# A change to a kernel

A Trainium2 kernel in raw Bass. Each change is traced through the code before it is run; then its result is given, and at the end why.

## The inputs

From the reference program:

~~~python
D_MODEL = 1024
BATCH = 1
SEQ = 512
DEPTH = 1
N_META = 16
BLOCK = 128
LEAD = BLOCK
FOX_HD = 64
FOX_HEADS = D_MODEL // FOX_HD
FOX_W = FOX_HEADS * FOX_HD
RET_HEADS = 4
RET_DK = D_MODEL // (2 * RET_HEADS)
RET_DV = 2 * RET_DK
RET_QK = RET_HEADS * RET_DK
RET_V = RET_HEADS * RET_DV
D_FF = ((8 * D_MODEL // 3 + 127) // 128) * 128
IN_SIZES = (FOX_W, FOX_W, FOX_W, FOX_HEADS, RET_QK, RET_QK, RET_V, RET_V, D_MODEL, D_MODEL)
N_IN = sum(IN_SIZES)
IN_SPLITS = [int(s) for s in np.cumsum(IN_SIZES)[:-1]]
EPS = 1e-6
GN_EPS = 1e-5
ROPE_BASE = 10000.0
FORGET_BIAS_INIT = 3.0
NEG = -1e30
_first_inputs = first_inputs
_narrow_inputs = first_inputs
CHUNK = 64
EPS_2 = 1e-5
N_BRANCH = 2
GMLP_BLOCK = 128
GMLP_WIDTH = 1024
GMLP_GROUPS = 8
GMLP_GDIM = GMLP_WIDTH // GMLP_GROUPS
SSM_INNER = 2 * D_MODEL
SSM_HEAD_DIM = 64
SSM_HEADS = SSM_INNER // SSM_HEAD_DIM
SSM_GROUPS = 4
SSM_HPG = SSM_HEADS // SSM_GROUPS
SSM_STATE = 128
SSM_CONV = 4
SSM_CHUNK = CHUNK
def setup_inputs(seed=0):
    out = dict(first_inputs(seed))
    for name, value in second_inputs(seed + 1).items():
        if name != "x":
            out[name + "_2"] = value
    for name, value in third_inputs(seed + 2).items():
        if name != "x":
            out[name + "_3"] = value
    return out
def setup_inputs(seed=0):
    import zlib
    import numpy as np
    out = dict(_drawn_inputs(seed))
    spreads = {}
    factors = {}
    for name, (base, spread) in spreads.items():
        noise = np.random.default_rng([zlib.crc32(name.encode()), seed]).standard_normal(out[name].shape)
        drawn = base * np.exp(spread * noise) if base else spread * noise
        out[name] = jnp.asarray(drawn.astype(out[name].dtype))
    for name, factor in factors.items():
        out[name] = (out[name] * factor).astype(out[name].dtype)
    return out
~~~

## The kernel

This version passes the check below. Parts that the changes do not touch are left out, as marked.

~~~python
from contextlib import ExitStack
import numpy as np
import concourse.bass as bass
from concourse import mybir
F32 = mybir.dt.float32
ALU = mybir.AluOpType
ACT = mybir.ActivationFunctionType
AX = mybir.AxisListType
P = 128
T = 512
META = 16
TM = T + META
# ... lines 13 to 27 left out
U_SUMS = W_SUMS + 24 * P
# ... lines 29 to 45 left out
class Own:
    def __init__(self, sem):
        self.sem, self.n, self.eng = Signal(sem, 0), 0, None
    def of(self, eng):
        self.eng = eng
        return self
# ... lines 52 to 55 left out
    def wait(self, n=None):
        self.eng.wait_ge(*self.sem(self.n if n is None else n))
# ... lines 58 to 122 left out
class Kernel:
    def __init__(self, nc, ctx):
        self.nc, self.ctx = nc, ctx
        self.sems = Semaphores(nc, ctx, 146)
        self.own_act, self.own_dve, self.own_pool = (Own(ctx.enter_context(nc.semaphore(f"own_{name}"))) for name in ("act", "dve", "pool"))
# ... lines 128 to 137 left out
    def bank(self, b, width=T, rows=P, at=0):
        return self.ps[0:rows, b * T + at:b * T + at + width]
    def wide(self, b, width, rows=P):
        return self.bank(b, rows=rows) if width == T else self.ps[0:rows, b * T:(b + 2) * T].rearrange("p (h n) -> p h n", n=T)[:, :, 0:HALF]
    def sb(self, ctx, name, width, rows=P):
        return ctx.enter_context(self.nc.sbuf_tensor(name, [rows, width], F32))
def split(ap):
    return ap.rearrange("p (h n) -> p h n", n=HALF)
class TileNorm:
    def __init__(self, K, X, U, gain, eps, made, width=T, bank=6):
        self.K, self.X, self.U, self.gain, self.eps, self.made, self.width, self.first_bank = K, X, U, gain, eps, made, width, bank
        self.acc, self.first_r = self.place(SCRATCH), self.place(SCRATCH + 3 * TM)
        self.sq = [self.place(SCRATCH + TM), self.place(SCRATCH + 2 * TM)]
# ... lines 151 to 164 left out
    def square(self, c):
        return self.sq[c % 2] if c else self.acc
    def prime_act(self, act):
        act.activation(self.K.primed[:, :], self.K.ones[:, 0:1], ACT.Ln)
# ... lines 169 to 174 left out
        act.activation(self.u(c), self.x(c), ACT.Copy, scale=self.gain(c)).then_inc(self.unscaled.h, 1)
# ... lines 176 to 194 left out
    def root_act(self, act):
        K, own = self.K, self.K.own_act.of(act)
        r = self.r() if self.width == T else split(self.r())
        act.wait_ge(*self.summed(1))
        own(act.activation(r, K.wide(self.first_bank, self.width), ACT.Ln, scale=1.0 / D, bias=K.eps[self.eps][:, :]))
        own.wait()
        act.activation(r, r, ACT.Exp, scale=-0.5).then_inc(self.rooted.h, 1)
class ScaledNorm(TileNorm):
# ... lines 203 to 207 left out
    def prime_act(self, act):
        act.activation(self.K.primed[:, :], self.K.ones[:, 0:1], ACT.Ln)
# ... lines 210 to 214 left out
        act.activation(self.u(c), self.x(c), ACT.Copy, scale=self.gain(c)).then_inc(self.unscaled.h, 1)
# ... lines 216 to 235 left out
class DoubleNorm(ScaledNorm):
# ... lines 237 to 251 left out
        K = self.K
# ... lines 253 to 259 left out
        act.activation(self.second_square(c), self.x(c), ACT.Square, scale=self.gain(c)).then_inc(self.squared.h, 1)
        if c == 0:
            act.wait_ge(*self.gained(1))
        act.activation(self.u(c), self.x(c), ACT.Copy, scale=self.K.gains[:, c:c + 1]).then_inc(self.unscaled.h, 1)
# ... lines 264 to 282 left out
    def root_act(self, act):
        K, own, r, second = self.K, self.K.own_act.of(act), self.first_r, self.second_r
        act.wait_ge(*self.summed(1))
        own(act.activation(r, K.bank(6), ACT.Ln, scale=1.0 / D, bias=K.eps[self.eps][:, :]))
        own.wait()
        act.activation(second, r, ACT.Exp, scale=-1.0).then_inc(self.rooted.h, 1)
        act.wait_ge(*self.rooted(1))
        act.activation(r, r, ACT.Exp, scale=-0.5).then_inc(self.rooted.h, 1)
        act.wait_ge(*self.weighed(1))
        own(act.activation(second, second, ACT.Ln, scale=1.0 / D, bias=K.eps[self.second_eps][:, :]))
        own.wait()
        act.activation(second, second, ACT.Exp, scale=-0.5).then_inc(self.rooted.h, 1)
    def scale_dve(self, dve, done):
        K, own, first, second = self.K, self.K.own_dve.of(dve), self.first_r, self.second_r
# ... lines 297 to 307 left out
class FeedForward:
    BANK = {1: 6, 2: 0, 6: 1, 3: 2, 4: 3, 5: 4, 7: 5}
    UP_ORDER, DOWN_ORDER = (1, 2, 3, 6, 5, 7, 4), (1, 2, 6, 5, 7, 3, 4)
    def __init__(self, K, X, U, up, down, norm, width=T, conv=None, out=None):
        self.K, self.X, self.U, self.up, self.down, self.norm, self.width, self.conv, self.out = K, X, U, up, down, norm, width, conv, out
# ... lines 313 to 349 left out
        K = self.K
# ... lines 351 to 366 left out
    def sums_pool(self, pool, plan, k):
        K, own = self.K, self.K.own_pool.of(pool)
# ... lines 369 to 382 left out
    def hidden_sums_pool(self, pool, p):
        own = self.K.own_pool.of(pool)
        (b11, b12), (b21, b22) = ([self.hidden(2 * p + j, k) for k in range(2)] for j in range(2))
        t1, t2, t4 = (self.hidden_sum(i, p) for i in range(3))
        pool.wait_ge(*self.products(2 * p + 2))
        own(pool.tensor_tensor(t1, b12, b11, ALU.subtract))
        own.wait()
        own(pool.tensor_tensor(t2, b22, t1, ALU.subtract))
# ... lines 391 to 407 left out
        K, norm, up = self.K, self.norm, self.up
# ... lines 409 to 426 left out
        K, up = self.K, plan is self.up
# ... lines 428 to 546 left out
    def first_dve(self, dve):
        K, norm = self.K, self.norm
# ... lines 549 to 560 left out
        t1, t2, t4 = (by(self.work(U_SUMS + i * KD // 2 * self.H, KD // 2 * self.H), self.H) for i in range(3))
        dve.wait_ge(*norm.scaled(KD))
        dve.tensor_tensor(t1, b12, b11, ALU.subtract).then_inc(self.half_sums.h, 1)
        dve.wait_ge(*self.half_sums(1))
        dve.tensor_tensor(t2, b22, t1, ALU.subtract).then_inc(self.half_sums.h, 1)
# ... lines 566 to 575 left out
    def five_dve(self, dve, j, at):
        own = self.K.own_dve.of(dve)
# ... lines 578 to 591 left out
    def convolve_dve(self, dve, g):
        K, own = self.K, self.K.own_dve.of(dve)
# ... lines 594 to 601 left out
        before = [own(dve.tensor_scalar(acc[ct], raw[ct], weight[ct][0], vector(K, name_b)(channel[ct]), ALU.mult, ALU.add))
                  for ct in range(2)]
# ... lines 604 to 617 left out
    def down_dve(self, dve, j, c):
        own, at, up = self.K.own_dve.of(dve), 2 * c * TM, self.up.groups
# ... lines 620 to 659 left out
class Halves:
# ... lines 661 to 676 left out
    def first_sums(self, eng, own, p, count):
        b11, b12, b21, b22 = (self.tiles(p, count, j, part) for j in range(2) for part in range(2))
        t1, t2, t4 = (by(self.sum(i, p, count), self.H) for i in range(3))
        own(eng.tensor_tensor(t1, b12, b11, ALU.subtract))
        own.wait()
        own(eng.tensor_tensor(t2, b22, t1, ALU.subtract))
# ... lines 683 to 693 left out
class Sevens:
# ... lines 695 to 697 left out
    def __init__(self, K, plans, banks, sums_at, parts_at, made=None, after=None, by_token=(), made_before=0):
        self.K, self.banks, self.sums_at, self.parts_at, self.made, self.made_before = K, banks, sums_at, parts_at, made, made_before
        self.after, self.by_token = after, by_token
# ... lines 701 to 718 left out
    def bank(self, x):
        return by(self.K.bank(self.banks[x]), self.H)
# ... lines 721 to 728 left out
    def sums_pool(self, pool, n, before_last=lambda: None):
        K, own = self.K, self.K.own_pool.of(pool)
# ... lines 731 to 755 left out
    def token_sums_pool(self, pool, n):
        own = self.K.own_pool.of(pool)
# ... lines 758 to 807 left out
        K = self.K
# ... lines 809 to 867 left out
    def five_into_dve(self, dve, j, c22):
        own = self.K.own_dve.of(dve)
# ... lines 870 to 883 left out
    def held_five_dve(self, dve, j):
        own, p = self.K.own_dve.of(dve), self.parts_at
# ... lines 886 to 900 left out
    def residual_dve(self, dve, j, X, tile, at):
        own, first, H = self.K.own_dve.of(dve), tile * TM, self.H
# ... lines 903 to 927 left out
class FirstMixer:
    def __init__(self, K, d, tables, X, U, plans, scratch, norm):
        self.K, self.d, self.tables, self.X, self.U, self.plans, self.scratch, self.norm = K, d, tables, X, U, plans, scratch, norm
        self.V = lambda name: vector(K, name)
# ... lines 932 to 945 left out
    def places(self):
# ... lines 947 to 951 left out
        self.cos, self.sin, self.t1 = A.put(TM), A.put(TM), A.put(TM)
# ... lines 953 to 963 left out
        self.sq, self.rr = self.ga + D, self.ga + D + 2 * TM
# ... lines 965 to 977 left out
    def take_signals(self):
        K = self.K
        self.s = {name: K.sems.take(n) for name, n in dict(
            line_loaded=32, line_cleared=1, line_scaled=1, line_made=2, line_copied=2, line_stored=16,
            loaded=16 * 4, ret_loaded=16 * 4, cleared=1, turned_meta=1,
            zs=1, ups=1, folded=1, exps=1, logs=1, sums=1, cm_masked=1, cm_made=1, cm_copied=1,
# ... lines 984 to 991 left out
        A, S, tb = self.A, self.s, self.tables
# ... lines 993 to 999 left out
        A, S, tb = self.A, self.s, self.tables
# ... lines 1001 to 1038 left out
    def gpsimd(self, pool):
        A, S, U = self.A, self.s, self.U
# ... lines 1041 to 1061 left out
        own, side, outs = self.K.own_pool.of(pool), self.side, self.outs
# ... lines 1063 to 1095 left out
        A, S = self.A, self.s
# ... lines 1097 to 1103 left out
        S = self.s
# ... lines 1105 to 1120 left out
        K, plan = self.K, self.plans["fox_f"]
# ... lines 1122 to 1132 left out
        K, A, S = self.K, self.A, self.s
# ... lines 1134 to 1136 left out
        pe.matmul(K.bank(2, rows=NSA_HEADS), A(self.bucket, NSA_HEADS, rows), A(self.hot + part * T, T, rows), start=True, stop=True)\
          .then_inc(S["line_made"].h, 1)
    def bias_line_dve(self, dve, part):
        K, A, S = self.K, self.A, self.s
# ... lines 1141 to 1143 left out
        K, A, S = self.K, self.A, self.s
# ... lines 1145 to 1158 left out
        K, S, U, plan = self.K, self.s, self.U, self.plans["fox_k"]
# ... lines 1160 to 1176 left out
    def key_square(self, n):
        return self.A(self.sq + (n % 2) * TM, TM)
# ... lines 1179 to 1181 left out
        K, S = self.K, self.s
# ... lines 1183 to 1188 left out
    def query_squares_pe(self, pe, j):
        K, A, S = self.K, self.A, self.s
        pe.wait_ge(*S["squared"](KD + j + 1))
        pe.wait_ge(*S["rooted"](KD + j))
        for i in range(2):
            last = pe.matmul(K.bank(6 + i), K.head_ones[:, :], A(self.sq + i * T, T), start=True, stop=True)
        last.then_inc(S["summed"].h, 1)
    def query_job_pe(self, pe, j):
        S = self.s
# ... lines 1198 to 1216 left out
        K, A, S, plan = self.K, self.A, self.s, self.plans["fox_v"]
# ... lines 1218 to 1243 left out
        K, A, S = self.K, self.A, self.s
# ... lines 1245 to 1280 left out
        A, S = self.A, self.s
# ... lines 1282 to 1294 left out
        K, A, S = self.K, self.A, self.s
# ... lines 1296 to 1307 left out
        K, A, S = self.K, self.A, self.s
# ... lines 1309 to 1317 left out
        K, A, S = self.K, self.A, self.s
# ... lines 1319 to 1322 left out
        A, S = self.A, self.s
# ... lines 1324 to 1330 left out
        K, A, S = self.K, self.A, self.s
# ... lines 1332 to 1373 left out
        S, plan = self.s, self.plans[name]
# ... lines 1375 to 1377 left out
        before = dict(ret_q=0, ret_k=2)[name]
        return plan.done(at // 2) if at % 2 else S["side"](before + at // 2 + 1)
    def channel_tile_pe(self, pe, name, c, src, stride):
        K, S, plan = self.K, self.s, self.plans[name]
# ... lines 1382 to 1393 left out
        K, S, U = self.K, self.s, self.U
# ... lines 1395 to 1440 left out
        S = self.s
# ... lines 1442 to 1455 left out
        K, A, S = self.K, self.A, self.s
# ... lines 1457 to 1502 left out
        S = self.s
# ... lines 1504 to 1518 left out
    def scalar(self, act):
        K, A, S, V = self.K, self.A, self.s, self.V
        own = K.own_act.of(act)
# ... lines 1522 to 1524 left out
        for n in range(KD):
# ... lines 1526 to 1531 left out
            if n == 2:
                act.wait_ge(*S["folded"](1))
                act.activation(A(self.fa, TM, H), A(self.fa, TM, H), ACT.Exp).then_inc(S["exps"].h, 1)
                act.wait_ge(*S["exps"](1))
                act.activation(A(self.fa, TM, H), A(self.fa, TM, H), ACT.Ln, bias=1.0).then_inc(S["logs"].h, 1)
        self.early.one_act(act, 0)
        self.key_root_act(act, own, KD - 1)
        for j in range(4):
            act.wait_ge(*self.early.read_all(j + 1))
            act.wait_ge(*S["summed"](KD + j))
            act.activation(A(self.sq, 2 * T), A(self.q + 2 * j * T, 2 * T), ACT.Square).then_inc(S["squared"].h, 1)
# ... lines 1543 to 1547 left out
            own(act.activation(r, self.query_sums(), ACT.Ln, scale=1.0 / 64, bias=A(self.eps, 1)))
            own.wait()
            act.activation(r, r, ACT.Exp, scale=-0.5).then_inc(S["rooted"].h, 1)
# ... lines 1551 to 1574 left out
    def key_root_act(self, act, own, n):
        S, r = self.s, self.key_inverse(n)
# ... lines 1577 to 1579 left out
        own(act.activation(split(r), self.key_sums(), ACT.Ln, scale=1.0 / 64, bias=self.A(self.eps, 1)))
        own.wait()
        act.activation(r, r, ACT.Exp, scale=-0.5).then_inc(S["rooted"].h, 1)
    def attention_act(self, act):
        K, A, S = self.K, self.A, self.s
# ... lines 1585 to 1587 left out
        for s in range(n + 8):
# ... lines 1589 to 1599 left out
            if s < n:
# ... lines 1601 to 1603 left out
                act.activation(Ls, Ls, ACT.Exp, scale=-1.0, bias=A(self.stat_min + c, 1), accum_out=A(self.stat_sum + c, 1))\
# ... lines 1605 to 1607 left out
            if s >= PAIR_UNITS:
                if rel == 0:
                    mm = A(self.mm + ((p - 1) % 2) * P, P)
                    act.wait_ge(*S["meta_less"](p))
                    act.activation(mm, mm, ACT.Exp, scale=-1.0).then_inc(S["meta_probs"].h, 1)
# ... lines 1613 to 1626 left out
        K, A = self.K, self.A
# ... lines 1628 to 1644 left out
    def retention_act(self, act):
        K, A, S, V = self.K, self.A, self.s, self.V
        ends = self.late_ends(("one", "open"))
        act.wait_ge(*S["ret_loaded"](16 * 4))
        for h in range(RET_HEADS):
# ... lines 1650 to 1659 left out
            act.activation(A(self.rstd, NT), A(self.rstd, NT), ACT.Sqrt).then_inc(S["rooted_ret"].h, 1)
# ... lines 1661 to 1663 left out
        A, S, V, D = self.A, self.s, self.V, self.side
# ... lines 1665 to 1684 left out
    def vector(self, dve):
        K, A, S, V = self.K, self.A, self.s, self.V
        own = K.own_dve.of(dve)
# ... lines 1688 to 1726 left out
        A, S = self.A, self.s
# ... lines 1728 to 1732 left out
        K, A, S = self.K, self.A, self.s
# ... lines 1734 to 1750 left out
        K, A, S = self.K, self.A, self.s
# ... lines 1752 to 1764 left out
        K, A, S = self.K, self.A, self.s
# ... lines 1766 to 1805 left out
        K, A, S = self.K, self.A, self.s
# ... lines 1807 to 1820 left out
        A, S = self.A, self.s
# ... lines 1822 to 1824 left out
    def total_dve(self, dve, own, p):
        A, S = self.A, self.s
# ... lines 1827 to 1833 left out
        dve.reciprocal(total, total).then_inc(S["shared"].h, 1)
    def tail_dve(self, dve, p):
        A, S = self.A, self.s
# ... lines 1837 to 1840 left out
    def rope_dve(self, dve, own, name, h):
        K, A, S = self.K, self.A, self.s
        place = self.place(name, h)
        out, w, n = (A(self.rq + h * T, T), T, h) if name == "ret_q" else (A(self.rk + h * TM, TM), TM, RET_HEADS + h)
        t1, cos, sin = A(self.t1, w), A(self.cos, w), A(self.sin, w)
# ... lines 1846 to 1849 left out
        for e in range(2):
            own(dve.tensor_tensor(t1[half(1 - e)], out[half(e)], sin[half(e)], ALU.mult))
# ... lines 1852 to 1854 left out
        dve.tensor_tensor(out, out, t1, ALU.add).then_inc(S["roped"].h, 1)
    def retention_dve(self, dve, own):
        K, A, S, V = self.K, self.A, self.s, self.V
# ... lines 1858 to 1861 left out
        for h in range(RET_HEADS):
# ... lines 1863 to 1892 left out
            own(dve.reciprocal(rstd, rstd))
# ... lines 1894 to 1907 left out
        S, D = self.s, self.side
# ... lines 1909 to 1929 left out
        A, S, D = self.A, self.s, self.outs
# ... lines 1931 to 1960 left out
class SecondMixer:
# ... lines 1962 to 1966 left out
        self.K, self.d, self.tables, self.X, self.U, self.plans, self.line, self.norm = K, d, tables, X, U, plans, sums, norm
        self.V = lambda name: vector(K, name)
# ... lines 1969 to 1989 left out
    def places(self):
# ... lines 1991 to 2009 left out
        self.zs, self.sq, self.gacc = self.seg, self.ab, self.ab + 2 * T
# ... lines 2011 to 2013 left out
        K = self.K
# ... lines 2015 to 2023 left out
        A, S, tb, d = self.A, self.s, self.tables, self.d
# ... lines 2025 to 2032 left out
        A, S, d = self.A, self.s, self.d
# ... lines 2034 to 2061 left out
        S = self.s
# ... lines 2063 to 2082 left out
        K, S = self.K, self.s
# ... lines 2084 to 2132 left out
        K, S = self.K, self.s
# ... lines 2134 to 2180 left out
        S = self.s
# ... lines 2182 to 2197 left out
        K, A, S = self.K, self.A, self.s
# ... lines 2199 to 2209 left out
        K, A, S = self.K, self.A, self.s
# ... lines 2211 to 2223 left out
        K, A, S = self.K, self.A, self.s
# ... lines 2225 to 2234 left out
        K, A, S = self.K, self.A, self.s
# ... lines 2236 to 2242 left out
        K, A, S = self.K, self.A, self.s
# ... lines 2244 to 2259 left out
        K, A, S = self.K, self.A, self.s
# ... lines 2261 to 2267 left out
        K, A, S = self.K, self.A, self.s
# ... lines 2269 to 2275 left out
        K, A, S = self.K, self.A, self.s
# ... lines 2277 to 2280 left out
    def gpsimd(self, pool):
        A, S = self.A, self.s
        pool.wait_ge(*self.norm.made(KD))
        pool.memset(A(self.eps, 1), 1e-5).then_inc(S["cleared"].h, 1)
        own, D = self.K.own_pool.of(pool), self.dense
# ... lines 2286 to 2334 left out
    def add_square_pool(self, pool, t):
        A, S = self.A, self.s
# ... lines 2337 to 2341 left out
        pool.tensor_tensor(acc, acc, A(self.sq + (t % 2) * T, T), ALU.add).then_inc(S["added"].h, 1)
    def relative_pool(self, pool, j):
        A, S = self.A, self.s
# ... lines 2345 to 2354 left out
        A, S = self.A, self.s
# ... lines 2356 to 2360 left out
    def scalar(self, act):
        K, A, S, V = self.K, self.A, self.s, self.V
        own = K.own_act.of(act)
# ... lines 2364 to 2366 left out
        act.activation(A(self.small + 2, 1, H), A(self.small + 1, 1, H), ACT.Exp).then_inc(S["rates"].h, 1)
        act.wait_ge(*S["folded"](1))
        dt = A(self.dt, T, H)
        own(act.activation(dt, dt, ACT.Exp))
        own.wait()
        act.activation(dt, dt, ACT.Ln, bias=1.0).then_inc(S["logs"].h, 1)
# ... lines 2373 to 2406 left out
        for j in range(12):
            D.one_act(act, j)
            if j == 1:
                rstd = A(self.rstd, NT * GMLP_GROUPS)
                act.wait_ge(*S["measured"](1))
                own(act.activation(rstd, rstd, ACT.Ln, bias=A(self.eps, 1)))
                own.wait()
                act.activation(rstd, rstd, ACT.Exp, scale=-0.5).then_inc(S["rooted_v"].h, 1)
# ... lines 2415 to 2445 left out
    def token_exps_act(self, act):
        A, S = self.A, self.s
        n = NT * SSM_HEADS
        act.wait_ge(*S["by_token"](1))
        act.activation(A(self.dk, n), A(self.dk, n), ACT.Exp)
        act.activation(A(self.end_n, n), A(self.end_n, n), ACT.Exp).then_inc(S["token_exps"].h, 1)
# ... lines 2452 to 2478 left out
        A, S = self.A, self.s
# ... lines 2480 to 2483 left out
    def decays_act(self, act, j):
        A, S = self.A, self.s
        at = (j % 2) * 2 * T
        act.wait_ge(*S["rel"](j + 1))
        act.activation(A(self.seg + at, 2 * T), A(self.seg + at, 2 * T), ACT.Exp).then_inc(S["decays"].h, 1)
        if j > IN_PSUM:
            act.wait_ge(*S["aged"](j))
        act.activation(self.age(j), A(self.ab + at, 2 * T), ACT.Exp).then_inc(S["aged_raw"].h, 1)
# ... lines 2492 to 2499 left out
    def square_act(self, act, t):
        A, S = self.A, self.s
# ... lines 2502 to 2507 left out
        else:
            if t > 2:
                act.wait_ge(*S["added"](self.adds_until(t - 2)))
            out = A(self.sq + (t % 2) * T, T)
# ... lines 2512 to 2515 left out
        A, S = self.A, self.s
# ... lines 2517 to 2526 left out
        A, S = self.A, self.s
# ... lines 2528 to 2532 left out
    def group_root_act(self, act, own, g):
        K, A, S = self.K, self.A, self.s
# ... lines 2535 to 2538 left out
        own(act.activation(r, K.bank(5), ACT.Ln, scale=1.0 / (4 * P), bias=A(self.eps, 1)))
        own.wait()
        act.activation(r, r, ACT.Exp, scale=-0.5).then_inc(S["groot"].h, 1)
    def vector(self, dve):
        K, A, S, V = self.K, self.A, self.s, self.V
        own = K.own_dve.of(dve)
# ... lines 2545 to 2645 left out
        A, S = self.A, self.s
# ... lines 2647 to 2689 left out
        K, A, S = self.K, self.A, self.s
# ... lines 2691 to 2694 left out
        own(dve.tensor_tensor(z, K.bank(4, rows=SSM_HEADS), self.norm.r()[H], ALU.mult))
# ... lines 2696 to 2713 left out
        K, A, S = self.K, self.A, self.s
# ... lines 2715 to 2723 left out
        acc, bank = self.A(self.bt + place * T, T), self.bank_of(place)
# ... lines 2725 to 2735 left out
        K, A, S = self.K, self.A, self.s
# ... lines 2737 to 2841 left out
class ThirdMixer:
# ... lines 2843 to 2859 left out
        self.out_side = ApartHalves(K.work, WORK, self.mixed, T, K.work, lambda i, p: self.rr + i * 2 * T + p * HALF_BANK)
    def places(self):
        A = self.A = Arena(self.K.work, WORK)
        self.mixed = A.put(KD * T)
        self.r, self.k, self.v = (A.put(4 * T) for _ in range(3))
        self.low, self.glow = A.put(T), A.put(T)
        self.bonus = A.put(4 * T)
        self.ar = A.put(8 * T)
        self.bias = A.put(7 * 2 * T)
        self.w1, self.kv2, self.win = self.bias, self.bias + 4096, self.bias + 5120
        self.ks = self.bias + NSA_HEADS * BIAS_W
        self.q = A.put(4 * T)
        self.vv = A.put(2 * T + HEAD)
        self.L, self.pt = A.put(3 * T), A.put(2 * T)
        self.lc, self.ptc = A.put(8 * CW), A.put(2 * P)
        self.kc, self.vbd = A.put(2 * CW), A.put(8 * HEAD)
        self.hid_k, self.hid_v = A.put(2 * CMP), A.put(8 * CW)
        self.w2, self.b2k, self.b2v = A.put(2 * HEAD), A.put(HEAD), A.put(HEAD)
        self.kx = A.put(3 * HEAD)
        self.gates, self.gw, self.seen = A.put(NT * GATE_W), A.put(HALF_BANK + GATE_W), A.put(1)
        self.ms, self.kms, self.ngain = A.put(48), A.put(1), A.put(3)
        self.stat_min, self.stat_sum = A.put(64), A.put(64)
        self.tail, self.cmp_stat = A.put(8), A.put(24)
        self.tmp = A.put(T)
        self.q_raw, self.k_raw, self.kv_raw = self.mixed, self.mixed + 4 * T, self.r
        self.sq_q, self.sq_k = self.L, self.mixed + 6 * T
        rest = self.mixed + 4 * T
        wide = (A.put(T),)
        self.pts, self.Ls = (self.pt, self.pt + T, rest, rest + T, *wide), (self.L, self.L + T, self.L + 2 * T, rest + 2 * T)
        self.lcs = (self.lc, rest + 3 * T, rest + 3 * T + 8 * CW, self.tmp)
        self.f = [self.mixed + i * T for i in range(4)] + [self.L + i * T for i in range(5)] + [rest + i * T for i in range(4)]
        nsa_top = A.top
        A.top = self.bias + (-self.bias) % P
        self.si, self.rr = A.put(8 * T), A.put(8 * T)
        self.an, self.vn = A.put(4 * T), A.put(4 * T)
        A.top = max(A.top, nsa_top)
        self.starts, self.lora, self.centre = A.put(T), A.put(T), A.put(P)
        self.masks = self.tmp
        self.ends = A.put(RWKV_TILES * CHUNKS)
        self.eps = A.put(1)
        self.st = self.mixed + 4 * T
        self.be, self.ce = (self.low, self.lora), (self.starts, self.hid_k)
        self.g2 = self.k
        self.bn, self.cn = 0, 4 * T
    def take_signals(self):
        K = self.K
        self.s = {name: K.sems.take(n) for name, n in dict(
            const_a=16 * 4, const_b=16 * 6, bias_landed=16 * P // LINES, lora_landed=16 * 2, scan_landed=16,
            cleared=1, k_cleared=1, mix_weights=1,
            kv_laid=1, kv_scaled=2, windows=4, q_done=3, q_squared=4, q_means=1, q_rooted=1, q_scaled=4, q_turned=4, q_ready=4,
            k_done=2, kv_copied=4, k_means=1, k_rooted=1, k_scaled=1, k_turned=2, k_ready=2, gates_read=2,
# ... lines 2911 to 2917 stand in the diff
    def take_scan_signals(self):
        K = self.K
        self.z = {name: K.sems.take(n) for name, n in dict(
            g2_landed=16, be_ready=4, v_turned=4, v_copied=4, bca_turned=4, bca_copied=4, scb=4, scb_masked=4, st_masked=4, ab_copied=4, rk_masked=4, scc=4, scc_masked=4,
            inv1=4, w0=4, w0_copied=4, l1=4, l1_copied=4, l2=4, l2_copied=4, l2_grown=4, l3=4, l3_copied=4, l3_grown=4, l4=4, l4_grown=4,
            m1=4, m1_copied=4, x16=4, m2=4, m2_grown=4, m3=4, m3_copied=4, x32=4, m4=4, m4_grown=4, gu=4, gu_copied=4,
            mt_copied=4, qt=4, qt_ready=4, fed=4, chained=24, state=28, y_started=4, y_done=4, y_copied=4,
            mean=4, squared=4, var=4, inverse=4, lifted=4, logged=2, gate=4, gate_copied=4,
            scaled=4, shifted=4, out=4, out_even=2, halves_early=1, halves_late=1).items()}
        self.made = K.sems.take(KD)
    def early_sync(self, sp):
        A, S, d, tb = self.A, self.s, self.d, self.tables
        sp.wait_ge(*self.norm.made(KD))
        sp.dma_start(A(self.gw, HALF_BANK + GATE_W), d["w_in_3"][0][(KD - 1) * P:KD * P, 1024:1024 + HALF_BANK + GATE_W])\
            .then_inc(S["const_a"].h, 16)
        for i in range(2):
            sp.dma_start(by(A(self.w1 + i * KK * P, KK * P), P), d["cmp_w1_3"][0][i].rearrange("(k p) m -> p k m", p=P))\
                .then_inc(S["const_a"].h, 16)
        sp.dma_start(A(self.seen, 1), tb["cmp_seen"]).then_inc(S["const_a"].h, 16)
        for at, src in ((self.w2, d["cmp_w2_3"][0][0]), (self.w2 + HEAD, d["cmp_w2_3"][0][1])):
            sp.dma_start(A(at, HEAD), src).then_inc(S["const_b"].h, 16)
        for at, i in ((self.b2k, 0), (self.b2v, 1)):
            sp.dma_start(A(at, HEAD), d["cmp_b2_3"][0][i, 0:HEAD].partition_broadcast(P)).then_inc(S["const_b"].h, 16)
        sp.dma_start(A(self.starts, T), tb["starts64"]).then_inc(S["const_b"].h, 16)
        sp.dma_start(A(self.centre, P), tb["head_centre"]).then_inc(S["const_b"].h, 16)
        sp.dma_start(A(self.lora, T, half(0)), d["w2_3"][0]).then_inc(S["lora_landed"].h, 16)
        sp.dma_start(A(self.lora, T, half(1)), d["a2_3"][0]).then_inc(S["lora_landed"].h, 16)
    def sync(self, sp):
        A, S, Z, d, tb = self.A, self.s, self.z, self.d, self.tables
        self.weights(sp, "nsa_in")
        self.weights(sp, "nsa_last")
        sp.wait_ge(*S["hidden"](1))
        for p in range(0, P, LINES):
            shifted = bass.AP(self.scratch.tensor, P - 1 - p, [[2 * T - 1, LINES], [2 * T * LINES, NSA_HEADS], [1, BIAS_W]])
            sp.dma_start(by(A(self.bias, NSA_HEADS * BIAS_W, slice(p, p + LINES)), BIAS_W), shifted).then_inc(S["bias_landed"].h, 16)
        self.weights(sp, "rwkv_in")
        self.weights(sp, "rwkv_rest")
        self.weights(sp, "w_out3")
        sp.wait_ge(*S["rw_ready"](2 * RWKV_SEVENS))
        sp.dma_start(self.tokens_of_x(), by(self.store, T)).then_inc(S["x_back"].h, 16)
        sp.wait_ge(*S["y_copied"](4))
        sp.dma_start(A(self.masks, 8 * HEAD), tb["chunk_masks"]).then_inc(S["scan_landed"].h, 16)
        sp.wait_ge(*Z["qt_ready"](4))
        sp.wait_ge(*Z["mt_copied"](4))
        sp.dma_start(A(self.g2, T), d["g2_3"][0]).then_inc(Z["g2_landed"].h, 16)
        self.weights(sp, "w_out3_last")
    def weights(self, sp, name):
        self.K.stream.run(sp, self.plans[name])
    def tokens_of_x(self):
        return by(self.X[:, 0:KD * TM], TM)[:, :, 0:T]
    def gpsimd(self, pool):
# ... lines 2969 to 2976 left out
        own, D = self.K.own_pool.of(pool), self.inputs
# ... lines 2978 to 2986 left out
        for t in range(RWKV_TILES):
            f = self.feature_buffers(t)
            pool.wait_ge(*S["summed_w"](t + 1))
            pool.tensor_tensor(f["sg"], f["cl"], f["sg"], ALU.subtract).then_inc(S["ex_ready"].h, 1)
            pool.wait_ge(*S["kk_ready"](t + 1))
            pool.tensor_tensor(f["ma"], f["a"], f["kk"], ALU.mult).then_inc(S["ma_ready"].h, 1)
            pool.wait_ge(*S["exps"](t + 1))
# ... lines 2994 to 3007 left out
    def feature_buffers(self, t):
        at = [self.A(x, T) for x in self.f]
        odd = t % 2
        return dict(sg=at[9 if odd else 0], a=at[10 if odd else 1], sq=at[11 if odd else 2], cl=at[12 if odd else 3],
                    kk=at[4], ma=at[5], k2=at[6], t1=at[7], e_pos=at[8])
# ... lines 3013 to 3175 left out
    def lora_pe(self, pe, t):
        K, A, S = self.K, self.A, self.s
        f = self.lora + t * P
        if t == 0:
            pe.wait_ge(*S["low_ready"](1))
            pe.wait_ge(*S["lora_landed"](16 * 2))
            pe.wait_ge(*S["k_ready"](2))
        else:
            pe.wait_ge(*S["lora_read"](t))
        pe.matmul(K.bank(0), A(f, P, half(0)), A(self.low, T, half(0)), start=True, stop=True)
        pe.matmul(K.bank(1), A(f, P, half(1)), A(self.low, T, half(1)), start=True, stop=True).then_inc(S["lora_done"].h, 1)
    def kk_sum_pe(self, pe, t):
        K, S = self.K, self.s
        pe.wait_ge(*S["kk_squared"](t + 1))
# ... lines 3190 to 3193 left out
        else:
            pe.wait_ge(*S["kk_rooted"](1))
        pe.matmul(K.bank(3), K.head_ones[:, :], self.feature_buffers(t)["sq"], start=True, stop=True).then_inc(S["kk_summed"].h, 1)
    def bonus_pe(self, pe, t):
        K, S = self.K, self.s
        pe.wait_ge(*S["t1_ready"](t + 1))
        if t < RWKV_TILES - 1:
            pe.wait_ge(*S["kk_rooted"](t + 2))
        else:
            pe.wait_ge(*S["bonus_copied"](t))
        pe.matmul(K.bank(3), K.head_ones[:, :], self.feature_buffers(t)["t1"], start=True, stop=True)\
            .then_inc(S["bonus_summed"].h, 1)
# ... lines 3206 to 3215 left out
    def attention_pe(self, pe):
# ... lines 3217 to 3223 left out
        for s in range(n + 5):
            if s < n:
                i, _, j, g, br = units[s]
                pe.wait_ge(*(S["scaled"](s - 1) if s > 1 else S["lora_read"](4)))
# ... lines 3228 to 3243 left out
    def weigh_four_pe(self, pe, units, four):
# ... lines 3245 to 3248 left out
        elif four == 8:
            pe.wait_ge(*S["kk_rooted"](4))
# ... lines 3251 to 3279 left out
    def scalar(self, act):
# ... lines 3281 to 3305 left out
        act.activation(A(self.ms, 32), A(self.ms, 32), ACT.Sqrt).then_inc(S["q_rooted"].h, 1)
        act.wait_ge(*S["k_means"](1))
        act.activation(A(self.ms + 32, 16), A(self.ms + 32, 16), ACT.Sqrt).then_inc(S["k_rooted"].h, 1)
# ... lines 3309 to 3318 left out
        act.activation(A(self.low, T, half(0)), A(self.low, T, half(0)), ACT.Tanh).then_inc(S["low_ready"].h, 1)
        act.activation(A(self.glow, T), A(self.glow, T), ACT.Sigmoid).then_inc(S["low_ready"].h, 1)
# ... lines 3321 to 3346 left out
        act.activation(A(self.kms, 1, slice(0, 2 * CMP)), A(self.kms, 1, slice(0, 2 * CMP)), ACT.Sqrt).then_inc(S["kc_rooted"].h, 1)
        self.square_kk_act(act, 1)
        self.lora_act(act, 1)
        self.inputs.one_act(act, 3)
        self.rwkv_stay_act(act, 3)
        self.root_kk_act(act, 1)
        self.exps_act(act, 1)
        act.wait_ge(*S["kc_turned"](1))
        for g in range(NSA_GROUPS):
            act.activation(A(self.kc + g * CW, CMP, half(g)), K.ps[half(g), 2 * T + 256 + g * CMP:2 * T + 256 + (g + 1) * CMP], ACT.Copy,
                           scale=A(self.ngain, 1, half(g))).then_inc(S["kc_ready"].h, 1)
        self.bonus_act(act, 0)
        self.square_kk_act(act, 2)
        self.lora_act(act, 2)
        self.inputs.one_act(act, 4)
        self.rwkv_stay_act(act, 4)
        self.root_kk_act(act, 2)
        self.exps_act(act, 2)
        self.bonus_act(act, 1)
        self.square_kk_act(act, 3)
        self.lora_act(act, 3)
        self.rwkv_stay_act(act, 5)
        self.root_kk_act(act, 3)
        self.exps_act(act, 3)
        self.bonus_act(act, 2)
        self.rwkv_stay_act(act, 6)
        self.bonus_act(act, 3)
        self.attention_act(act)
        self.scan_act(act)
    def rwkv_stay_act(self, act, k):
        K, A, S = self.K, self.A, self.s
        for n in (2 * k, 2 * k + 1):
            tile = RWKV_ORDER[n]
            act.wait_ge(*self.rwkv_done(n))
            act.activation(A(self.r + tile * T, T), self.rwkv_raw(n), ACT.Copy, scale=self.V("rwkv_mix")(RWKV_IN + tile))\
                .then_inc(S["rw_stay"].h, 1)
    def lora_act(self, act, t):
        K, S, V, f = self.K, self.s, self.V, self.feature_buffers(t)
        act.wait_ge(*S["lora_done"](t + 1))
        if t == 0:
            act.wait_ge(*S["q_turned"](4))
        elif t == 1:
            act.wait_ge(*S["k_turned"](2))
        else:
            act.wait_ge(*S["features"](t - 1))
            act.wait_ge(*S["ma_ready"](t - 1))
        act.activation(f["sg"], K.bank(0), ACT.Sigmoid, bias=V("w0_3")(t))
        act.activation(f["a"], K.bank(1), ACT.Sigmoid, bias=V("a0_3")(t)).then_inc(S["lora_read"].h, 1)
    def square_kk_act(self, act, t):
        S, f = self.s, self.feature_buffers(t)
        act.wait_ge(*S["rw_ready"](RWKV_ORDER.index(4 + t) + 1))
        if t > 1:
            act.wait_ge(*S["kk_ready"](t - 1))
# ... lines 3400 to 3407 stand in the diff
        if t:
            act.wait_ge(*S["r_ready"](t))
            act.wait_ge(*S["features"](t))
        act.activation(f["e_pos"], f["cl"], ACT.Exp, scale=-E_HALF)
        act.wait_ge(*S["ex_ready"](t + 1))
        act.activation(f["sg"], f["sg"], ACT.Exp, scale=-E_HALF)
        act.activation(f["cl"], f["cl"], ACT.Exp, scale=E_HALF).then_inc(S["exps"].h, 1)
    def bonus_act(self, act, t):
        S = self.s
        act.wait_ge(*S["bonus_summed"](t + 1))
        act.activation(self.A(self.bonus + t * T, T), self.K.bank(3), ACT.Copy).then_inc(S["bonus_copied"].h, 1)
    def attention_act(self, act):
        K, A, S = self.K, self.A, self.s
        units = self.units()
        n = len(units)
        for s in range(n + 3):
            if s >= 3:
                u = s - 3
                i = units[u][0]
                act.wait_ge(*S["turned"](u + 1))
                if u > 4:
                    act.wait_ge(*S["weighed"]((u - 5) // 4 + 1))
                act.activation(A(self.pts[u % 5], (i + 1) * P), K.bank(2 + u % 2, (i + 1) * P), ACT.Copy).then_inc(S["copied"].h, 1)
            if s < n:
                i = units[s][0]
                Ls = A(self.Ls[s % 4], (i + 1) * P)
                act.wait_ge(*S["scaled"](s + 1))
                act.activation(Ls, Ls, ACT.Exp, scale=-1.0, bias=A(self.stat_min + s, 1), accum_out=A(self.stat_sum + s, 1))\
                    .then_inc(S["probs"].h, 1)
            step, x = s % 16, s // 16
            if s < n and step == 5:
                act.wait_ge(*S["c_biased"](x + 1))
                seen = by(A(self.lcs[x], 8 * CW), CW)[:, :, 0:8 * self.TILES[x] + 7]
                act.activation(seen, seen, ACT.Exp, scale=-SCALE).then_inc(S["c_probs"].h, 1)
            if s < n and step == 10:
                act.wait_ge(*S["c_turned"](x + 1))
                if x:
                    act.wait_ge(*S["c_weighed"](x))
                act.activation(A(self.ptc, 2 * P), K.bank(6, 2 * P, P, 2 * P), ACT.Copy).then_inc(S["c_copied"].h, 1)
            if s == 38:
                for x in range(2):
                    self.copy_y_act(act, x)
        for x in range(2, NT):
            self.copy_y_act(act, x)
    def copy_y_act(self, act, x):
        K, A, S = self.K, self.A, self.s
        i = self.TILES[x]
        act.wait_ge(*S["weighed"](8 * (x // 2) + 8))
        act.wait_ge(*S["c_weighed"](x + 1))
        act.activation(A.blocks(self.mixed + i * P, NT, T, P), by(K.bank(self.y_bank_of(i)), P), ACT.Copy).then_inc(S["y_copied"].h, 1)
    def vector(self, dve):
        K, A, S, V = self.K, self.A, self.s, self.V
        own = K.own_dve.of(dve)
# ... lines 3461 to 3488 left out
        own(dve.reciprocal(A(self.ms, 32), A(self.ms, 32)))
# ... lines 3490 to 3496 left out
        own(dve.reciprocal(A(self.ms + 32, 16), A(self.ms + 32, 16)))
# ... lines 3498 to 3514 left out
        self.features_dve(dve, own, 3)
        self.rwkv_shift_dve(dve, 6)
        self.attention_dve(dve, own)
        self.scan_dve(dve)
    def rwkv_shift_dve(self, dve, k):
        K, A, S = self.K, self.A, self.s
        if k < RWKV_SEVENS:
            D, H, raw = self.inputs, HALF_BANK, self.raws
            if k:
                dve.wait_ge(*S["rw_ready"](2 * k))
            D.three_into_dve(dve, k, A(raw, H))
            D.five_into_dve(dve, k, A(raw + 3 * H, H))
            D.all_into_dve(dve, k, by(A(raw + H, 2 * H), H))
        for n in (2 * k, 2 * k + 1):
            tile = RWKV_ORDER[n]
            dve.wait_ge(*S["rw_stay"](n + 1))
            moved = A(self.r + tile * T + 1, T - 1)
            dve.scalar_tensor_tensor(out=moved, in0=self.rwkv_raw(n)[:, 0:T - 1], scalar=self.V("rwkv_mix")(tile), in1=moved,
                                     op0=ALU.mult, op1=ALU.add).then_inc(S["rw_ready"].h, 1)
    def compressed_keys_dve(self, dve, own):
        K, A, S = self.K, self.A, self.s
        rows = slice(0, 2 * CMP)
        x, ms = A(self.kx, HEAD, rows), A(self.kms, 1, rows)
        dve.wait_ge(*S["second"](1))
        own(dve.tensor_tensor(x, K.bank(2, HEAD, 2 * CMP), A(self.b2k, HEAD, rows), ALU.add))
        for g in range(NSA_GROUPS):
            for rep in range(4):
                part = slice(32 * rep, 32 * rep + 32)
                dve.tensor_tensor(A(self.vbd + g * 256 + rep * HEAD, HEAD, part), K.ps[part, 2 * T + (1 + g) * HEAD:2 * T + (2 + g) * HEAD],
                                  A(self.b2v, HEAD, part), ALU.add).then_inc(S["vbd_ready"].h, 1)
        own.wait()
        own(dve.tensor_tensor_reduce(out=A(self.kx + HEAD, HEAD, rows), in0=x, in1=x, scale=1.0, scalar=0.0, op0=ALU.mult, op1=ALU.add,
                                     accum_out=ms))
        own.wait()
        dve.tensor_scalar(ms, ms, 1.0 / HEAD, 1e-6, ALU.mult, ALU.add).then_inc(S["kc_means"].h, 1)
    def scale_compressed_dve(self, dve, own):
        A, S = self.A, self.s
        rows = slice(0, 2 * CMP)
        x, twice, ms = A(self.kx, HEAD, rows), A(self.kx + HEAD, 2 * HEAD, rows), A(self.kms, 1, rows)
        dve.wait_ge(*S["kc_rooted"](1))
        own(dve.reciprocal(ms, ms))
        own.wait()
        dve.tensor_scalar(by(twice, HEAD), same(x, 2), ms, None, ALU.mult).then_inc(S["kc_scaled"].h, 1)
    def features_dve(self, dve, own, t):
        A, S, V, f = self.A, self.s, self.V, self.feature_buffers(t)
        r, k = A(self.r + t * T, T), A(self.k + t * T, T)
        dve.wait_ge(*S["lora_read"](t + 1))
        dve.wait_ge(*S["const_b"](16 * 6))
        if t > 1:
            dve.wait_ge(*S["r_ready"](t - 1))
        dve.tensor_tensor_scan(f["cl"], A(self.starts, T), f["sg"], 0.0, ALU.mult, ALU.add).then_inc(S["summed_w"].h, 1)
# ... lines 3566 to 3584 stand in the diff
                                 op1=ALU.mult)
        dve.tensor_tensor(k, f["k2"], f["cl"], ALU.mult)
        dve.tensor_copy(A(self.ends + t * CHUNKS, CHUNKS), f["e_pos"][:, CHUNK - 1:T:CHUNK])
        dve.wait_ge(*S["ma_ready"](t + 1))
        dve.wait_ge(*S["r_ready"](t + 1))
        dve.wait_ge(*S["t1_ready"](t + 1))
        dve.tensor_tensor(r, f["ma"], f["cl"], ALU.mult).then_inc(S["features"].h, 1)
    def attention_dve(self, dve, own):
        K, A, S = self.K, self.A, self.s
        units = self.units()
        n = len(units)
        dve.wait_ge(*S["bias_landed"](16 * P // LINES))
        dve.wait_ge(*S["features"](4))
        dve.wait_ge(*S["gates_read"](2))
        dve.wait_ge(*S["c_cleared"](1))
        for s in range(n + 1):
            if s < n:
                i, _, j, g, br = units[s]
                w = (i + 1) * P
                dve.wait_ge(*S["scored"](s + 1))
                if s > 3:
                    dve.wait_ge(*S["turned"](s - 3))
                dve.tensor_tensor_reduce(out=A(self.Ls[s % 4], w), in0=K.bank(s % 2, w),
                                         in1=A(self.bias + (g * 4 + j) * BIAS_W + (3 - i) * P, w), scale=SCALE, scalar=BIG,
                                         op0=ALU.add, op1=ALU.min, accum_out=A(self.stat_min + s, 1)).then_inc(S["scaled"].h, 1)
            if s:
                u = s - 1
                i, _, j, g, br = units[u]
                probs = A(self.Ls[u % 4], (i + 1) * P)
                dve.wait_ge(*S["probs"](u + 1))
                own(dve.reciprocal(A(self.tail + u % 2, 1), A(self.stat_sum + u, 1)))
                own.wait()
                dve.tensor_scalar(probs, probs, A(self.tail + u % 2, 1), A(self.gates + i * GATE_W + 3 * (4 * g + j) + 1 + br, 1),
                                  ALU.mult, ALU.mult).then_inc(S["weighted"].h, 1)
            step, x = s % 16, s // 16
            if s < n and step == 4:
                self.compressed_scores_dve(dve, own, x)
            if s < n and step == 7:
                self.compressed_share_dve(dve, own, x)
    def compressed_scores_dve(self, dve, own, x):
        K, A, S = self.K, self.A, self.s
        i, seen = self.TILES[x], 8 * self.TILES[x] + 7
        lc = by(A(self.lcs[x], 8 * CW), CW)[:, :, 0:seen]
        low = A(self.cmp_stat, 8)
        first = 3 * P - i * P + CMP_BLOCK - 1
        bias = by(A(self.bias, NSA_HEADS * BIAS_W), BIAS_W)[:, :, first:first + CMP_STRIDE * (seen - 1) + 1:CMP_STRIDE]
        scores = K.bank(6, 8 * CW).rearrange("p (j g n) -> p g j n", g=NSA_GROUPS, n=CW)[:, :, :, 0:seen]
        dve.wait_ge(*S["c_scored"](x + 1))
        if x:
            dve.wait_ge(*S["c_turned"](x))
        own(dve.tensor_tensor(lc.rearrange("p (g j) n -> p g j n", g=NSA_GROUPS), scores,
# ... lines 3636 to 3640 left out
    def compressed_share_dve(self, dve, own, x):
# ... lines 3642 to 3648 left out
        own(dve.reciprocal(total, total))
# ... lines 3650 to 3657 left out
    def scan_pool(self, pool):
# ... lines 3659 to 3687 left out
        own = self.K.own_pool.of(pool)
# ... lines 3689 to 4001 left out
    def scan_act(self, act):
# ... lines 4003 to 4066 left out
        for pair in range(2):
            act.wait_ge(*Z["var"](2 * pair + 2))
            act.activation(A(self.si + 2 * pair * T, 2 * T), K.ps[:, 6 * T:8 * T], ACT.Ln, scale=1.0 / HEAD, bias=A(self.eps, 1))\
               .then_inc(Z["logged"].h, 1)
            act.wait_ge(*Z["logged"](pair + 1))
            for t in (2 * pair, 2 * pair + 1):
                act.activation(self.scale(t), self.scale(t), ACT.Exp, scale=-0.5).then_inc(Z["inverse"].h, 1)
# ... lines 4074 to 4081 left out
    def scan_dve(self, dve):
# ... lines 4083 to 4165 left out
        own = K.own_dve.of(dve)
# ... lines 4167 to 4183 left out
VECTORS = [(name, name) for name in (
    "norm_ffn1", "norm_mix", "norm_ffn2", "ret_gn", "b_gate", "fox_q_norm", "fox_k_norm", "mix_norm_w_2", "gate_bias_2", "ssm_conv_b_2",
    "ssm_norm_w_2", "ffn_norm_w_2", "ffn_conv_b_2", "final_norm_w_2", "ssm_conv_w_2", "ffn_conv_w_2", "norm1_g_3", "norm2_g_3",
    "conv_b_3", "w0_3", "a0_3", "k_k_3", "k_a_3", "ln_x_w_3", "ln_x_b_3", "r_k_3")] \
# ... lines 4188 to 4414 left out
~~~

## The check

Each version is built for the chip and then run in the instruction-level simulator with its race detector on. The run must end, and the outputs must be finite and agree with the reference within bounds. A version can fail by a data race, a semaphore race, a deadlock, NaN or inf, wrong values, a read of memory that it has not written, or a refusal by the build. The simulator fills memory that was never written with NaN and refuses most reads of bytes that still belong to an earlier tile.

## Change 1, to the kernel above

~~~diff
--- before.py
+++ after.py
@@ -2911,7 +2911,7 @@
             hidden=1, hidden_copied=1, hidden_turned=1, activated=2, second=1, kc_means=1, kc_rooted=1, kc_scaled=1, kc_turned=1, kc_ready=2, vbd_ready=8,
             rw_done=7 - RWKV_SEVENS, rw_stay=14, rw_ready=14,
             x_stored=16, x_back=16, u_summed=2,
-            low_ready=2, lora_done=4, lora_read=4, kk_squared=4, kk_summed=4, kk_rooted=4, summed_w=4, ex_ready=4, exps=4,
+            low_ready=2, lora_done=4, lora_read=4, kk_squared=4, kk_summed=4, kk_guarded=4, kk_rooted=4, summed_w=4, ex_ready=4, exps=4,
             kk_ready=4, ma_ready=4, r_ready=4, features=4, t1_ready=4, bonus_summed=4, bonus_copied=4, bonus_ready=4,
             scored=64, scaled=64, probs=64, weighted=64, turned=64, copied=64, weighed=16, y_copied=4,
             c_scored=4, c_biased=4, c_probs=4, c_weighted=4, c_turned=4, c_copied=4, c_weighed=4, c_cleared=1).items()}
@@ -3400,8 +3400,11 @@
         act.activation(f["sq"], self.A(self.k + t * T, T), ACT.Square, scale=self.V("k_k_3")(t)).then_inc(S["kk_squared"].h, 1)
     def root_kk_act(self, act, t):
         S, f = self.s, self.feature_buffers(t)
-        act.wait_ge(*S["kk_summed"](t + 1))
-        act.activation(f["sq"], self.K.bank(3), ACT.Sqrt).then_inc(S["kk_rooted"].h, 1)
+        own = self.K.own_act.of(act)
+        act.wait_ge(*S["kk_guarded"](t + 1))
+        own(act.activation(f["sq"], f["sq"], ACT.Ln))
+        own.wait()
+        act.activation(f["sq"], f["sq"], ACT.Exp, scale=-0.5).then_inc(S["kk_rooted"].h, 1)
     def exps_act(self, act, t):
         S, f = self.s, self.feature_buffers(t)
         act.wait_ge(*S["summed_w"](t + 1))
@@ -3566,19 +3569,20 @@
         if t:
             dve.wait_ge(*S["ma_ready"](t))
             dve.wait_ge(*S["r_ready"](t))
-            dve.wait_ge(*S["bonus_summed"](t))
             dve.wait_ge(*S["features"](t))
         own(dve.tensor_scalar(f["k2"], f["a"], -1.0, V("k_a_3")(t), ALU.add, ALU.mult))
+        dve.wait_ge(*S["kk_summed"](t + 1))
+        dve.tensor_scalar(f["sq"], self.K.bank(3), 1e-24, None, ALU.max).then_inc(S["kk_guarded"].h, 1)
+        own.wait()
+        own(dve.scalar_tensor_tensor(out=f["k2"], in0=f["k2"], scalar=1.0, in1=k, op0=ALU.add, op1=ALU.mult))
+        own.wait()
+        if t:
+            dve.wait_ge(*S["bonus_summed"](t))
+        dve.scalar_tensor_tensor(out=f["t1"], in0=r, scalar=V("r_k_3")(t), in1=f["k2"], op0=ALU.mult, op1=ALU.mult)\
+           .then_inc(S["t1_ready"].h, 1)
         dve.wait_ge(*S["kk_rooted"](t + 1))
-        own(dve.tensor_scalar(f["sq"], f["sq"], 1e-12, None, ALU.max))
-        own.wait()
-        own(dve.reciprocal(f["sq"], f["sq"]))
-        own(dve.scalar_tensor_tensor(out=f["k2"], in0=f["k2"], scalar=1.0, in1=k, op0=ALU.add, op1=ALU.mult))
-        own.wait()
         dve.scalar_tensor_tensor(out=f["kk"], in0=k, scalar=V("k_k_3")(t), in1=f["sq"], op0=ALU.mult, op1=ALU.mult)\
            .then_inc(S["kk_ready"].h, 1)
-        dve.scalar_tensor_tensor(out=f["t1"], in0=r, scalar=V("r_k_3")(t), in1=f["k2"], op0=ALU.mult, op1=ALU.mult)\
-           .then_inc(S["t1_ready"].h, 1)
         dve.wait_ge(*S["kk_ready"](t + 1))
         dve.wait_ge(*S["exps"](t + 1))
         dve.scalar_tensor_tensor(out=self.chunks_of(t, 0), in0=by(f["kk"], CHUNK), scalar=-1.0, in1=by(f["sg"], CHUNK), op0=ALU.mult,
~~~

### Trace

1. The hunks, in order.
 - Hunk 1 adds the signal `kk_guarded=4` to the dictionary passed to `K.sems.take`.
 - Hunk 2 rewrites `root_kk_act`. It read PSUM bank 3 with Sqrt after `kk_summed`. It now waits for `kk_guarded(t + 1)`, runs Ln in place on `f["sq"]`, does an `own` wait, then runs Exp with scale -0.5 in place and increments `kk_rooted`.
 - Hunk 3, `features_dve`: `bonus_summed(t)` moves down to just before the `t1` write. A new `tensor_scalar` max reads bank 3 and writes `f["sq"]`. The old max and reciprocal go. The `t1` product now comes before the `kk` product.

2. Signal counts. `kk_guarded` is incremented once per `features_dve(t)`, t = 0..3, so it reaches 4, equal to the declared 4. `root_kk_act(t)` waits for t+1 = 1..4. `kk_rooted` still gets one increment per tile, now on the Exp. `t1_ready` and `kk_ready` still get one each. The body of `Semaphores.take` is left out, so how one more signal moves the later ones among the 146 semaphores cannot be followed. That stays a residual risk.

3. Arithmetic. The old value was 1/max(sqrt(s), 1e-12). The new one is exp(-0.5·ln(max(s, 1e-24))) = 1/sqrt(max(s, 1e-24)). Since sqrt(1e-24) = 1e-12, these are equal. For s = 0, ln(1e-24) is about -55.3 and exp(27.6) is about 1e12, finite; 1e-24 is a normal fp32 number. The clamp precedes the Ln, so no zero reaches it. `head_ones` still feeds bank 3 unchanged.

4. Operands of the new `dve.tensor_scalar(f["sq"], self.K.bank(3), 1e-24, None, ALU.max)`. The input is one PSUM tensor [128, 512] fp32, the output an SBUF place of T = 512 columns. The Trainium skill's PSUM page lets VectorE read PSUM and limits it to one PSUM tensor input; there is exactly one. The two activations are SBUF to SBUF on ScalarE, and `own` comes from `self.K.own_act.of(act)`, the form used elsewhere.

5. Who touches `f["sq"]`? Tiles 0 and 2 use `at[2]`, tiles 1 and 3 use `at[11]`. Chain for t = 0: ACT Square increments `kk_squared`; PE waits for it and reads `f["sq"]` in `kk_sum_pe`, incrementing `kk_summed`; DVE waits `kk_summed(1)` and overwrites `f["sq"]`; ACT waits `kk_guarded(1)`, Ln, own wait, Exp, `kk_rooted`; DVE waits `kk_rooted(1)` and reads it for `kk`. Each hand-over has a wait on the producer's completion. The Ln-to-Exp pair on one engine is closed by `own.wait()`.
 Reuse: `square_kk_act(2)` waits `kk_ready(1)`, so tile 0's last read is finished; `square_kk_act(3)` waits `kk_ready(2)` for tile 1.

6. Bank 3: can PE overwrite it while DVE reads? The reader changed from ACT to DVE, while the PE waits still name `kk_rooted`. `kk_rooted(t+1)` follows `kk_guarded(t+1)`, which is the completion of the DVE read, so those waits are now stronger. `kk_sum_pe(1)` waits `kk_rooted(1)`: the read of tile 0 is over. `bonus_pe(0)` waits `kk_rooted(2)`: the read of tile 1 is over. `bonus_pe(2)` waits `kk_rooted(4)`. `bonus_pe(3)` waits `bonus_copied(3)`, which lies behind `bonus_pe(2)`. `weigh_four_pe` waits `kk_rooted(4)` too. The branch of `kk_sum_pe` for the other tiles is left out and untouched. ACT's own read of bank 3, `bonus_act`, comes after `bonus_summed`, hence after that `kk_rooted`. No bank conflict is found.

7. `t1` and the moved `bonus_summed`. `at[7]` is common to all tiles, and `bonus_pe(t-1)` reads it. The wait `bonus_summed(t)` still stands directly before the `t1` write. What lost its protection is the `k2` write (`at[6]`) and the guard. `k2` is read by `t1` and by `k = k2*cl` of tile t-1, both on DVE, and `features(t)` is waited before the new `k2`. The printed PE code reads `t1`, not `k2`. `sq` is covered in step 5.

8. `k2` chain: `own(tensor_scalar k2)`, then the guard, then `own.wait()` before `in0=f["k2"]`, then another `own.wait()` before `t1` reads it. The guard carries another semaphore and does not disturb the count. The last `own.wait()` also precedes `k = k2*cl`.

9. Reads of `k` and `r`, now earlier than `kk_rooted`. Both come from DVE's own `rwkv_shift_dve`, so a wait must cover them. For `k`, `square_kk_act(t)` waits `rw_ready(RWKV_ORDER.index(4 + t) + 1)`, and `kk_summed(t + 1)` is downstream of that through `kk_squared`. For `r`, the `own.wait()` before the `t1` write covers it: the increment it waits for is on a DVE instruction issued after the `rwkv_shift_dve` of that tile. The final `r` write still waits `t1_ready(t + 1)` and `r_ready(t + 1)`.

10. Deadlock? ACT at `root_kk_act(t)` now needs DVE to reach the guard of tile t. Before it DVE waits `lora_read(t+1)` (ACT, issued before `root_kk_act(t)`), `const_b`, `r_ready(t-1)`, `ma_ready(t)`, `r_ready(t)`, `features(t)` (all of tile t-1 or earlier) and `kk_summed(t+1)`, which needs the earlier `square_kk_act(t)`.
 Could DVE be stuck in a `rwkv_shift_dve` ahead of `features_dve(t)`, waiting for a later `rwkv_stay_act`? `exps_act(1)`, printed right after `root_kk_act(1)`, already waits `summed_w(2)` from `features_dve(1)`, and `rwkv_stay_act(act, 4)` comes after it. The passing order therefore already had tile 1's scan before shift 4; likewise for 5 and 6.

11. The cycle most worth testing: `bonus_summed(t)` in DVE needs `bonus_pe(t-1)`, which waits `t1_ready(t)` and `kk_rooted(t+1)`. The latter needs `kk_guarded(t+1)`. With t = 1: the guard of tile 1 stands above the `bonus_summed(1)` wait, so `kk_guarded(2)` fires, ACT does Ln/Exp, `kk_rooted(2)` fires, `bonus_pe(0)` runs, and DVE goes on. Had the wait stayed at its old place above the guard, this would have closed a ring; moving it opens it. At t = 3: guard 4, `kk_rooted(4)`, `bonus_pe(2)`, `bonus_summed(3)`, `t1`, the same.
 At t = 2, `kk_sum_pe(2)` needs bank 3 free: `bonus_act(0)` precedes `square_kk_act(2)` on ACT and depends on `bonus_summed(1)`, met already.

12. `kk` at `at[4]`: the prior pool read in `ma` of t-1 is closed by `ma_ready(t)`. Pool waits `kk_ready(t + 1)` before reading, unchanged. The earlier `t1_ready` releases `bonus_pe`, which is still held by `kk_rooted(t + 2)` or `bonus_copied`.

13. Weighing. The riskiest new access is DVE's read of bank 3 inside a PE/ACT/DVE ring; it is closed for hazards by `kk_rooted` following `kk_guarded`, and for progress by the moved `bonus_summed(t)` wait. What remains is the unseen semaphore allocator. The forecast is that the version passes.

Verdict before the run: it passes the check (chance of passing: 88 in 100).

### Result

The version passed the check. It also gave the right result on a Trainium2 chip.

## Why change 1 passed

A near version deadlocked:

~~~text
DeadlockException: Deadlock detected!
simulate(): machine quiescent with 20 timeline(s) still parked — deadlock:
  core 0 I-12345: parked on SemWait { wait: SyncWait { sync_type: semaphore, id: 151, ant_name: Some("stage_signal_51"), wait_mode: sem_ge_imm, wait_value: Some(7), wait_reg: None }, receive_overhead_ns: 29 }
  core 0 I-18005: parked on SemWait { wait: SyncWait { sync_type: semaphore, id: 150, ant_name: Some("stage_signal_50"), wait_mode: sem_ge_imm, wait_value: Some(7), wait_reg: None }, receive_overhead_ns: 8 }
[cut]
~~~

From that version to this one:

~~~diff
--- before.py
+++ after.py
@@ -3570,5 +3570,4 @@
             dve.wait_ge(*S["ma_ready"](t))
             dve.wait_ge(*S["r_ready"](t))
-            dve.wait_ge(*S["bonus_summed"](t))
             dve.wait_ge(*S["features"](t))
         own(dve.tensor_scalar(f["k2"], f["a"], -1.0, V("k_a_3")(t), ALU.add, ALU.mult))
@@ -3578,4 +3577,6 @@
         own(dve.scalar_tensor_tensor(out=f["k2"], in0=f["k2"], scalar=1.0, in1=k, op0=ALU.add, op1=ALU.mult))
         own.wait()
+        if t:
+            dve.wait_ge(*S["bonus_summed"](t))
         dve.scalar_tensor_tensor(out=f["t1"], in0=r, scalar=V("r_k_3")(t), in1=f["k2"], op0=ALU.mult, op1=ALU.mult)\
            .then_inc(S["t1_ready"].h, 1)
~~~

The change puts DVE into the path to `kk_rooted`: `root_kk_act` now waits `kk_guarded(t + 1)`, which DVE's max raises. `bonus_pe(t-1)` waits `kk_rooted(t+1)` before it raises `bonus_summed(t)`. So a DVE wait on `bonus_summed(t)` above the guard closes a ring. At t = 1, DVE waits for `bonus_summed(1)`, PE's `bonus_pe(0)` for `kk_rooted(2)`, ACT for `kk_guarded(2)`, and DVE has not issued that guard.

The near version has exactly this wait, just before `features(t)`. Its only difference from the passing one is the place of `dve.wait_ge(*S["bonus_summed"](t))`. The message reports a quiescent machine with 20 timelines parked; its two printed waits, for 7 on `stage_signal_51` and `stage_signal_50`, are not tied to names in the code, so they do not name the ring; the code's waits prove it, and moving this one wait removed the deadlock.

In the original kernel the early wait was harmless, because ACT read bank 3 after `kk_summed(t + 1)` and needed nothing that DVE issues after that wait.

The moved wait still stands directly before the write of `f["t1"]`, the buffer that `bonus_pe` reads, so that protection remains. Bank 3 stays safe because `kk_rooted` follows the completed DVE read through `kk_guarded`. The deciding rule, that a wait must not precede its own producer's cause on an in-order stream, comes from the code's waits.

The trace in hindsight. The forecast was right. Step 11 decided it: it walked the ring at t = 1 and t = 3 with correct counts and said that the wait "at its old place above the guard" would close it, which is the near version. Step 6 took the `else` branch of `kk_sum_pe` as the case t = 1 although its conditions are left out. Step 7 counted readers of `k2` from printed lines only. Step 2 left the allocator open. The pass shows that none of these breaks this version in the simulator, and the chip run gave the right result.

To carry over. When a step between two engines is moved to a third, trace what that engine waits for before issuing it, and place any wait that depends on the step's result after it, but still before the write it protects.
